# A change to a kernel

A Trainium2 kernel in raw Bass. Each change is traced through the code before it is run; then its result is given, and at the end why.

## The inputs

From the reference program:

~~~python
D_MODEL = 1024
BATCH = 1
SEQ = 512
DEPTH = 1
D_MIX = D_MODEL
D_CONV = D_MIX // 2
CONV_GROUPS = 8
CONV_GROUP_DIM = D_CONV // CONV_GROUPS
CONV_WIDTH = 3
GDN_HEADS = 4
GDN_HEAD_DIM = (D_MIX - D_CONV) // GDN_HEADS
GDN_WIDTH = GDN_HEADS * GDN_HEAD_DIM
GDN_CONV_WIDTH = 4
GDN_CHUNK = 64
D_FF = 2816
NORM_EPS = 1e-6
D_IN_PROJ = 3 * D_CONV + 4 * GDN_WIDTH + 2 * GDN_HEADS
DEPTH_2 = 2
N_A_LAYERS = DEPTH_2 // 2
N_B_LAYERS = DEPTH_2 - N_A_LAYERS
MEM_LEN = 256
MEM_HEADS = 4
MEM_HEAD_DIM = 64
MEM_W = MEM_HEADS * MEM_HEAD_DIM
MIX_W = D_MODEL
MAIN_W = MIX_W - MEM_W
GLA_HEADS = 4
GLA_DV = MAIN_W // GLA_HEADS
GLA_DK = GLA_DV // 2
GLA_RANK = 16
GLA_GATE_NORM = 16.0
GLA_CHUNK = 16
NSA_HEADS = 12
NSA_GROUPS = 4
NSA_HEAD_DIM = MAIN_W // NSA_HEADS
NSA_REP = NSA_HEADS // NSA_GROUPS
CMP_BLOCK = 32
CMP_STRIDE = 16
CMP_HIDDEN = 128
SEL_BLOCK = 64
SEL_TOPK = 16
WINDOW = 512
Q_BLOCK = 64
REL_BUCKETS = 32
REL_MAX_DIST = 128
FFN_DIM = 2816
EPS = 1e-6
def setup_inputs(seed=0):
    out = dict(first_inputs(seed))
    for name, value in second_inputs(seed + 1).items():
        if name != "x":
            out[name + "_2"] = value
    return out
def setup_inputs(seed=0):
    import zlib
    import numpy as np
    out = dict(_drawn_inputs(seed))
    spreads = {}
    factors = {'gdn_A_log': 2.868,
     'gdn_dt_bias': 8.0,
     'gdn_out_norm': 3.243,
     'norm_mix_2': 4.145,
     'norm_mem_2': 8.0,
     'norm_ffn_2': 4.966,
     'conv_b_2': 8.0,
     'gla_b_gate_2': 8.0,
     'gla_out_norm_2': 8.0,
     'kv_norm_2': 8.0,
     'cmp_pos_2': 16.49,
     'cmp_b1_2': 64.0,
     'cmp_b2_2': 200.0,
     'final_norm_2': 22.635,
     'rel_bias_2': 3.527}
    for name, (base, spread) in spreads.items():
        noise = np.random.default_rng([zlib.crc32(name.encode()), seed]).standard_normal(out[name].shape)
        drawn = base * np.exp(spread * noise) if base else spread * noise
        out[name] = jnp.asarray(drawn.astype(out[name].dtype))
    for name, factor in factors.items():
        out[name] = (out[name] * factor).astype(out[name].dtype)
    return out
~~~

## The kernel

This version passes the check below. Parts that the changes do not touch are left out, as marked.

~~~python
import concourse.bass as bass
import numpy as np
from concourse import mybir
from contextlib import ExitStack
ALU = mybir.AluOpType
ACT = mybir.ActivationFunctionType
AX = mybir.AxisListType.X
F32 = mybir.dt.float32
F32R = mybir.dt.float32r
I32 = mybir.dt.int32
P = 128
S = 512
D = 1024
KD = D // P
# ... lines 15 to 17 left out
M = 256
# ... lines 19 to 26 left out
        self.name, self.iters, self.panels, self.tiles, self.xs, self.need = name, iters, panels, tiles, xs, need
# ... lines 28 to 46 left out
            s.before = {t["bank"]: bank_last[t["bank"]] for t in s.tiles if t["bank"] in bank_last}
            for t, tile in enumerate(s.tiles):
                bank_last[tile["bank"]] = (tile["by"], self.evac(s, s.iters - 1, t))
# ... lines 50 to 90 left out
def build(nc, A, out):
    with ExitStack() as ctx:
        sems = {}
        def sem(name):
            if name not in sems:
                sems[name] = ctx.enter_context(nc.semaphore(name))
            return sems[name]
# ... lines 98 to 122 left out
        sg = region(6).rearrange("p (b s) -> p b s", s=S)
        cv = region(8).rearrange("p (b s) -> p b s", s=S)
        rows = region(9, 2).rearrange("p (t c) -> p t c", c=D)
        stage = region(13)[:, 0:NPT * P].rearrange("p (t c) -> p t c", c=P)
        bank = [ctx.enter_context(nc.psum_tensor(f"bank{b}", [P, S], F32)) for b in range(8)]
        def panel(w, k, c0, cols, step=0, row0=0, nrow=P, first=0, pitch=None):
            def src(i):
                at = c0 + i * step if step else c0
                return w[row0:row0 + k * nrow, bass.ds(at, cols)].rearrange("(k p) n -> p k n", p=nrow)
# ... lines 132 to 138 left out
        def down_stage(k, w, need):
# ... lines 140 to 146 left out
                tiles.append({"bank": m, "rows": P, "cols": S, "token": False, "by": "dve", "terms": terms})
            return Dense(f"ffn{k}_down", KD // 2, panels, tiles, (g,), need)
        def hidden(k):
            return ("cv_prod", NF * (k - 1) + CREDIT) if k >= 2 else None
# ... lines 151 to 158 left out
        def mem_stage(l):
            w = A["w_mem_kv_2"][l]
            tiles = [features(u, u, P, 0, by="act") for u in range(2)]
            for tile in tiles:
# ... lines 163 to 169 stand in the diff
        mem_sq = region(11).rearrange("p (k m) -> p k m", m=M)
        mixed = arena[:, 5 * R + R // 2:8 * R].rearrange("p (t s) -> p t s", s=S)
        XFILL = [8, 8, 8, 8, 8, 0, 8, 8, 8, 14, 8]
        def xfill(k):
            return ("x_ready", sum(XFILL[:k + 1]))
        w_mix = A["w_mix_in"][0]
        stages = ffn(0, A["ffn1_w_in"][0], A["ffn1_w_out"][0], 0)
        stages += [
            Dense("mix_ba", 1, [[panel(w_mix, KD, 7 * 512, 8)]],
# ... lines 179 to 182 left out
            out_stage("mix_out", A["w_mix_out"][0], 2)]
        stages += ffn(1, A["ffn2_w_in"][0], A["ffn2_w_out"][0], 3)
        w_gla = A["gla_w_in_2"][0]
        GQ, GK, GV, GG, GR, GM = 0, 384, 768, 1536, 2304, 2320
        stages += [
            mem_stage(0),
            Dense("gla_rest", 1, [[panel(w_gla, KD, GR, 16)]] + [[panel(w_gla, KD, GM + P * u, P)] for u in range(2)],
# ... lines 190 to 201 left out
            Dense("gla_out", 4, [p for j in range(2) for p in (
                                 [panel(A["w_out_2"][0], 8, P * j, P, 2 * P, nrow=96)],
                                 [panel(A["w_out_2"][0], 2, P * j, P, 2 * P, row0=768)])],
# ... lines 205 to 208 left out
        stages += ffn(2, A["w_up_2"][0], A["w_down_2"][0], 6)
        w_kv, w_nsa = A["w_kv_shared_2"], A["nsa_w_in_2"][0]
# ... lines 211 to 213 left out
        stages += [
            mem_stage(1),
            Dense("kv_f", 1, [[panel(w_kv, KD, c + P * u, P)] for c in (0, 256, 512, 1024) for u in range(2)],
# ... lines 217 to 221 left out
            Dense("nsa_q", 1, [head_pair(t) for t in range(6)],
# ... lines 223 to 227 left out
            out_stage("nsa_out", A["w_out_2"][1], 9)]
        stages += ffn(3, A["w_up_2"][1], A["w_down_2"][1], 10)
# ... lines 230 to 246 left out
        def load_panels(sp, name):
            s = plan.stages[name]
            def body(i):
                for j, dmas in enumerate(s.panels):
                    if not isinstance(i, int) or s.panel0 + i * len(s.panels) + j >= SLOTS:
                        before = plan.ahead(s, i, j, -SLOTS)
                        if before[0].split:
                            sp.wait_ge(sem("w_lo"), plan.split(*before))
                        else:
                            sp.wait_ge(sem("pe_segment"), plan.used(*before))
                    for nrow, first, shape, src in dmas:
# ... lines 258 to 264 left out
                        sp.dma_start(dst, src(i))\
                          .then_inc(sem(f"w_landed{s.slot[j]}"), 16)
            body(0)
            if s.iters > 1:
                with sp.Fori(1, s.iters) as i:
# ... lines 270 to 274 left out
        def split_hi(act, s, i, j):
# ... lines 276 to 280 left out
            nc.scalar.activation(wH[:, half_slot(s, i, j), 0:n], raw[:, k, 0:n], ACT.Copy).then_inc(sem("w_hi"), 1)
# ... lines 282 to 290 left out
        def split_ahead(act, s, i, j):
            if not isinstance(i, int):
                split_hi(act, *plan.ahead(s, i, j, 1))
            elif s.panel0 + i * len(s.panels) + j + 1 < plan.panels:
# ... lines 295 to 297 left out
        def split_lo(pool, name):
# ... lines 299 to 301 left out
            def body(i):
                for j in range(len(s.panels)):
                    k, h, n = s.slot[j], half_slot(s, i, j), extent(s, j)
                    pool.wait_ge(sem("w_hi"), plan.split(s, i, j))
# ... lines 306 to 315 stand in the diff
                pe.wait_ge(sem("evac_dve"), plan.evac(p, p.iters - 1, len(p.tiles) - 1))
            for by, value in s.before.values():
                pe.wait_ge(sem("evac_" + by), value)
            def body(i):
                seen = -1
                for t, tile in enumerate(s.tiles):
                    acc = bank[tile["bank"]]
                    earlier = [u for u in range(t) if s.tiles[u]["bank"] == tile["bank"]]
                    later = [u for u in range(t, len(s.tiles)) if s.tiles[u]["bank"] == tile["bank"]]
                    if earlier:
                        pe.wait_ge(sem("evac_" + s.tiles[earlier[-1]]["by"]), plan.evac(s, i, earlier[-1]))
                    elif s.iters > 1:
                        pe.wait_ge(sem("evac_" + s.tiles[later[-1]]["by"]), plan.evac(s, i - 1, later[-1]))
                    terms = tile["terms"]
                    for q, (j, nrow, first, width, x) in enumerate(terms):
                        if j > seen:
                            if s.split:
                                pe.wait_ge(sem("w_lo"), plan.split(s, i, j))
# ... lines 334 to 339 stand in the diff
                            if tile["token"]:
                                last = pe.matmul(acc[0:tile["rows"], 0:width], xh[0:nrow, x, tile["x"]], w,
                                                 start=a, stop=z)
# ... lines 343 to 384 left out
        def nothing(eng, s, i, t):
            pass
        def up_evac_act(act, s, i, t):
            if t < 2:
                act.wait_ge(sem("evac_dve"), plan.evac(s, i - 1, t + 2))
                act.wait_ge(sem("pe_segment"), plan.full(s, i, t))
                nc.scalar.activation(sg[:, t, :], bank[t][:], ACT.Silu).then_inc(sem("evac_act"), 1)
        def up_evac_dve(dve, s, i, t):
# ... lines 393 to 396 left out
            nc.vector.tensor_tensor(g[:, bass.ds(2 * i + t - 2, 1), :], bank[t][:].rearrange("p (o s) -> p o s", o=1),
                                    sg[:, t - 2:t - 1, :], ALU.mult).then_inc(sem("evac_dve"), 1)
        def residual(scale):
            def evac(dve, s, i, t):
                dve.wait_ge(sem("pe_segment"), plan.full(s, i, t))
                h = hT[:, bass.ds(len(s.tiles) * i + t, 1), :]
                b = bank[s.tiles[t]["bank"]][:].rearrange("p (o s) -> p o s", o=1)
                nc.vector.scalar_tensor_tensor(out=h, in0=b, scalar=scale, in1=h, op0=ALU.mult, op1=ALU.add)\
                  .then_inc(sem("evac_dve"), 1)
            return evac
        def norm_act(act, r, ready):
            for k in range(KD):
# ... lines 409 to 411 left out
                nc.scalar.activation(sq[:, k % 2, :], hT[:, k, :], ACT.Square).then_inc(sem("sq"), 1)
            act.wait_ge(sem("sq_summed"), r + 1)
            nc.scalar.activation(rstd[:], bank[7][:], ACT.Ln, bias=eps[:], scale=1.0 / D).then_inc(sem("rms"), 1)
            act.wait_ge(sem("rms"), 2 * r + 1)
            nc.scalar.activation(rstd[:], rstd[:], ACT.Exp, scale=-0.5).then_inc(sem("rms"), 1)
        def norm_pool(pool, r):
            for k in range(1, KD):
# ... lines 419 to 421 left out
                nc.gpsimd.tensor_tensor(rstd[:], sq[:, 0, :] if k == 1 else rstd[:], sq[:, k % 2, :], ALU.add)\
# ... lines 423 to 426 left out
        def norm_dve(dve, r):
            dve.wait_ge(sem("rms"), 2 * r + 2)
        def scaled_act(act, f, free=None):
            if free:
                act.wait_ge(sem("pe_segment"), free)
            for k in range(KD):
                act.wait_ge(sem("xn"), nfill(f) + k + 1)
                nc.scalar.activation(xH[:, k, :], xn[:, k % 2, :], ACT.Copy).then_inc(sem("x_hi"), 1)
# ... lines 435 to 450 left out
        def load_sp(sp):
            for name, (first, n) in PAR_AT.items():
# ... lines 453 to 457 left out
                while at < n:
                    tile, row = divmod(first + at, P)
                    k = min(n - at, P - row)
                    sp.dma_start(stage[row:row + k, tile, :], flat[at:at + k]).then_inc(sem("par_staged"), 16)
# ... lines 462 to 470 left out
        def turn(pe, o, i, k=P):
            return pe.transpose(o, i, ident[0:k, 0:k])
# ... lines 473 to 487 left out
        def load_act(act):
            act.sem_inc(sem("evac_act"), CREDIT_EV)
            for k in range(0, KD, 2):
                act.wait_ge(sem("x_turned"), k + 1)
                nc.scalar.activation(hT[:, k, :], bank[4 + k % 4][:], ACT.Copy).then_inc(sem("h_act"), 1)
        def load_dve(dve):
            dve.sem_inc(sem("evac_dve"), CREDIT_EV)
            dve.sem_inc(sem("pe_segment"), CREDIT_PE)
            dve.sem_inc(sem("cv_prod"), CREDIT)
# ... lines 497 to 512 left out
        BETA, GC, EG, BG, DL, GL = range(6)
# ... lines 514 to 534 left out
        def ba_evac_act(act, s, i, t):
# ... lines 536 to 538 left out
            else:
# ... lines 540 to 544 left out
                nc.scalar.activation(ab[:, 2, :], ab[:, 2, :], ACT.Exp, scale=-1.0).then_inc(sem("decay_act"), 1)
                act.wait_ge(sem("decay_act"), 3)
                nc.scalar.activation(ab[:, 2, :], ab[:, 2, :], ACT.Ln, bias=1.0).then_inc(sem("decay_act"), 1)
        def ba_evac_dve(dve, s, i, t):
# ... lines 549 to 557 left out
            nc.vector.scalar_tensor_tensor(out=ab[:, 1, :], in0=ab[:, 1, :], scalar=0.0, in1=ab[:, 2, :],
                                           op0=ALU.max, op1=ALU.add).then_inc(sem("decay_dve"), 1)
# ... lines 560 to 568 left out
        def in_evac(eng_name):
            def evac(eng, s, i, t):
# ... lines 571 to 575 left out
                if eng_name == "act":
                    nc.scalar.activation(o, b, ACT.Copy).then_inc(sem("evac_act"), 1)
# ... lines 578 to 580 left out
        def stage_end(name):
            s = plan.stages[name]
            ends = {}
            for t, tile in enumerate(s.tiles):
                ends[tile["by"]] = plan.evac(s, s.iters - 1, t)
            return [(sem("evac_" + by), v) for by, v in ends.items()]
# ... lines 587 to 589 left out
        def squares(act, n, src):
            if n >= 2:
                act.wait_ge(sem("sum_mix"), n - 1)
            nc.scalar.activation(sq[:, n % 2, :], src, ACT.Square).then_inc(sem("sq_mix"), 1)
        def inverse_root(act, n, tile):
            act.wait_ge(sem("norm_mix"), n + 1)
            nc.scalar.activation(tile, tile, ACT.Exp, scale=-0.5).then_inc(sem("inv_mix"), 1)
# ... lines 597 to 605 left out
        def gdn_act(act):
            wait_all(act, stage_end("mix_in"))
            for t in range(12):
                nc.scalar.activation(U[:, 28 + t, :], U[:, 12 + t, :], ACT.Copy,
                                     scale=column("gdn_conv_w", 36 + t)).then_inc(sem("qkv_tap"), 1)
                if t % 3 == 2:
                    c = t // 3
                    act.wait_ge(sem("sc_in"), c + 1)
                    nc.scalar.activation(U[:, 4 + c, :], U[:, 8 + c, :], ACT.Copy,
                                         scale=column("conv_short_w", 8 + c)).then_inc(sem("sc_tap"), 1)
            nc.scalar.activation(H4[:, Z], H4[:, Z], ACT.Silu).then_inc(sem("z_silu"), 1)
            for t in range(12):
                act.wait_ge(sem("qkv_conv"), 12 * (t // 4 + 1))
                nc.scalar.activation(U[:, 28 + t, :], U[:, 28 + t, :], ACT.Silu).then_inc(sem("qkv_silu"), 1)
# ... lines 620 to 638 left out
            for h in range(4):
                act.wait_ge(sem("gdn_sum"), h + 1)
                nc.scalar.activation(H4[:, GBC, h], bank[4 + h][:], ACT.Copy).then_inc(sem("gbc"), 1)
            act.wait_ge(sem("gdn_sum"), 9)
            nc.scalar.activation(col[:, BETA:GC + 1, :].rearrange("p a (h c) -> p a h c", h=4),
                                 bank[7][:, 0:32].rearrange("p (a c h) -> p a h c", a=2, c=4),
                                 ACT.Copy).then_inc(sem("cols"), 1)
# ... lines 646 to 657 left out
            for t in range(4):
                act.wait_ge(sem("sc_out"), t + 1)
                nc.scalar.activation(xH[:, t, :], U[:, t, :], ACT.Copy).then_inc(sem("x_hi"), 1)
            act.wait_ge(sem("cols"), 4)
            for h in range(4):
                act.wait_ge(sem("v_turned"), h + 1)
                for c in range(4):
                    nc.scalar.activation(B[:, V, 4 * h + c], bank[7][:, c * P:(c + 1) * P], ACT.Copy,
                                         scale=col[:, BETA, 4 * h + c:4 * h + c + 1]).then_inc(sem("vb"), 1)
# ... lines 667 to 671 left out
            for h in range(4):
                act.wait_ge(sem("uw_sum"), 4 + h + 1)
                nc.scalar.activation(H4[:, WT, h], bank[4 + h][:], ACT.Copy).then_inc(sem("wt"), 1)
# ... lines 675 to 687 left out
            for h in range(4):
                act.wait_ge(sem("gdn_out"), 4 + h + 1)
                nc.scalar.activation(xH[:, 4 + h, :], H4[:, OT, h], ACT.Copy).then_inc(sem("x_hi"), 1)
        def gdn_dve(dve):
            wait_all(dve, stage_end("mix_in"))
# ... lines 693 to 696 left out
            for g in range(3):
                for tap in range(1, 4):
                    for t in range(4 * g, 4 * g + 4):
# ... lines 700 to 702 left out
                        nc.vector.scalar_tensor_tensor(
                            out=U[:, 28 + t, tap:], in0=U[:, 12 + t, :S - tap],
                            scalar=column("gdn_conv_w", 12 * (3 - tap) + t), in1=U[:, 28 + t, tap:],
                            op0=ALU.mult, op1=ALU.add).then_inc(sem("qkv_conv"), 1)
                        n += 1
            for tap in range(1, 3):
                for t in range(4):
# ... lines 710 to 712 left out
                    nc.vector.scalar_tensor_tensor(
                        out=U[:, 4 + t, tap:], in0=U[:, 8 + t, :S - tap],
                        scalar=column("conv_short_w", 4 * (2 - tap) + t), in1=U[:, 4 + t, tap:],
                        op0=ALU.mult, op1=ALU.add).then_inc(sem("sc_conv"), 1)
# ... lines 717 to 788 left out
            for h in range(4):
                dve.wait_ge(sem("uw_sum"), h + 1)
                nc.vector.tensor_copy(H4[:, UU, h], bank[h][:]).then_inc(sem("uu"), 1)
            VN, ST = H4[:, T0], H4[:, T1]
            dve.wait_ge(sem("uw_sum"), 8)
            for c in range(TT):
# ... lines 795 to 805 left out
                for h in range(4):
# ... lines 807 to 809 left out
                    else:
                        if h == 0:
                            dve.wait_ge(sem("state"), 4 * c)
                        nc.vector.scalar_tensor_tensor(out=o, in0=ST[:, (c - 1) % 2, h * P:(h + 1) * P],
                                                       scalar=col[:, GL, 4 * h + c:4 * h + c + 1], in1=b,
                                                       op0=ALU.mult, op1=ALU.add).then_inc(sem("state"), 1)
# ... lines 816 to 839 left out
        def gdn_pe(pe):
            wait_all(pe, stage_end("mix_in"))
# ... lines 842 to 848 left out
            pe.wait_ge(sem("evac_act"), plan.evac(plan.stages["mix_ba"], 0, 0))
# ... lines 850 to 895 left out
            for n in range(1, LEVELS):
                pe.wait_ge(sem("nm"), n + 1)
                for g in range(4):
# ... lines 899 to 901 left out
                    elif n == 1:
# ... lines 903 to 925 left out
            for h in range(4):
# ... lines 927 to 929 left out
                last.then_inc(sem("uw_sum"), 1)
            for h in range(4):
# ... lines 932 to 934 left out
                last.then_inc(sem("uw_sum"), 1)
# ... lines 936 to 970 left out
        memT = region(7).rearrange("p (k m) -> p k m", m=M)
        mem_rows = region(9).rearrange("p (t c) -> p t c", c=D)
        mem_rstd = region(10)[:, 0:M]
        memK = region(6)[:, 1024:1536].rearrange("p (j m) -> p j m", m=M)
        memV = region(6)[:, 1536:2048].rearrange("p (t c) -> p t c", c=M)
        memQ = region(6)[:, 0:1024].rearrange("p (j s) -> p j s", s=S)
        def mem_load(sp, l, after):
# ... lines 978 to 1008 stand in the diff
                                               op0=ALU.mult, op1=ALU.mult).then_inc(sem("mem_dve"), 1)
        def copy_out(eng, by, dst, src, scale=1.0):
            if by == "act":
                nc.scalar.activation(dst, src, ACT.Copy, scale=scale).then_inc(sem("evac_act"), 1)
            elif scale == 1.0:
                nc.vector.tensor_copy(dst, src).then_inc(sem("evac_dve"), 1)
            else:
                nc.vector.tensor_scalar(dst, src, scale, None, ALU.mult).then_inc(sem("evac_dve"), 1)
        def evac_to(by, place):
            def evac(eng, s, i, t):
# ... lines 1019 to 1021 left out
                dst, nrow, ncol, scale = place(i, t)
                src = bank[s.tiles[t]["bank"]][0:nrow, 0:ncol]
                if len(dst.shape) == 3:
                    src = src.rearrange("p (o s) -> p o s", o=1)
                copy_out(eng, by, dst, src, scale)
            return evac
        def mem_place(i, t):
            return (memK[:, t, :], P, M, 1.0) if t < 2 else (memV[:, t - 2, :], P, M, 1.0)
        mem_p = region(10).rearrange("p (u m) -> p u m", m=M)
# ... lines 1031 to 1034 left out
        def mem_attn_pe(pe, l, first_wait):
            wait_all(pe, first_wait)
            for r in range(NROUND + 2):
                if r < NROUND:
                    j, tp = divmod(r, 2)
                    n = NROUND * l + r
                    for half in range(2):
# ... lines 1042 to 1044 left out
                        for t in range(2):
                            at = (2 * tp + t) * P
                            last = pe.matmul(bank[4 + half][:, t * M:(t + 1) * M], memQ[f, j, at:at + P],
# ... lines 1048 to 1078 left out
        def mem_attn_act(act, l, f, x0):
            for r in range(NROUND + 1):
                if r < NROUND:
                    n = NROUND * l + r
                    for half in range(2):
# ... lines 1084 to 1086 left out
                        for t in range(2):
                            u = 2 * half + t
                            nc.scalar.activation(mem_p[:, 4 * (r % 2) + u, :], bank[4 + half][:, t * M:(t + 1) * M],
                                                 ACT.Exp, bias=mstat[:, r % 2, 0, u:u + 1], scale=0.125,
# ... lines 1091 to 1100 left out
            for j in range(2):
                act.wait_ge(sem("m_out"), NROUND * l + 2 * j + 2)
                if l == 0:
                    nc.scalar.activation(mixed[:, x0 + j, :], bank[2 + j][:], ACT.Copy).then_inc(sem("mixed"), 1)
                    continue
                nc.scalar.activation(xH[:, x0 + j, :], bank[2 + j][:], ACT.Copy).then_inc(sem("x_hi"), 1)
# ... lines 1107 to 1156 left out
        def gate_pe(pe):
            pe.wait_ge(*stage_end("gla_rest")[0])
# ... lines 1159 to 1162 left out
        def gate_dve(dve):
            dve.wait_ge(sem("gate_landed"), 16 * 7)
            for h in range(NH):
                dve.wait_ge(sem("gate_sum"), h + 1)
                nc.vector.tensor_scalar(gb[:, h * S:(h + 1) * S], bank[4 + h][0:GDK, :], p96[:, 2 + h:3 + h], None,
                                        ALU.add).then_inc(sem("gate_dve"), 1)
# ... lines 1169 to 1178 left out
        def gate_act(act):
# ... lines 1180 to 1182 left out
            nc.scalar.activation(gx, gx, ACT.Exp, scale=-1.0).then_inc(sem("gate_act"), 1)
            act.wait_ge(sem("gate_act"), 2)
            nc.scalar.activation(gx, gx, ACT.Ln, bias=1.0).then_inc(sem("gate_act"), 1)
# ... lines 1186 to 1188 left out
        def gla_dve(dve):
            wait_all(dve, stage_end("gla_k") + stage_end("gla_q"))
# ... lines 1191 to 1235 left out
        def gla_act(act):
            for n in range(len(WIDTHS)):
                act.wait_ge(sem("lvl_x"), 2 * n + 2)
                nc.scalar.activation(gx, gx, ACT.Exp, scale=1.0 / 16).then_inc(sem("lvl_exp"), 1)
            for t in range(8):
                act.wait_ge(sem("go_sum"), t + 1)
                nc.scalar.activation(go[:, t, :], bank[t % 4][0:96, :], ACT.Copy).then_inc(sem("go"), 1)
# ... lines 1243 to 1245 left out
            for h in range(NH):
                act.wait_ge(sem("sum_mix"), 16 + 2 * h + 2)
                nc.scalar.activation(gn[:, h, :], bank[4 + h][0:96, :], ACT.Ln, bias=eps[0:96], scale=1.0 / GDV)\
# ... lines 1249 to 1251 left out
            nc.scalar.activation(region(2, 2)[0:96], region(2, 2)[0:96], ACT.Silu).then_inc(sem("gg_silu"), 1)
        def squares96(act, t):
            act.wait_ge(sem("sum_mix"), 16 + t - 1)
            nc.scalar.activation(sq[0:96, t % 2, :], go[:, t, :], ACT.Square).then_inc(sem("sq_mix"), 1)
        def gla_pe(pe):
            wait_all(pe, stage_end("gla_g") + stage_end("gla_v"))
            for n, w in enumerate(WIDTHS + [0]):
# ... lines 1259 to 1267 left out
                elif n == 1:
# ... lines 1269 to 1302 left out
        def gla_out_dve(dve):
            for t in range(8):
                dve.wait_ge(sem("inv_mix"), 16 + t // 2 + 1)
                nc.vector.scalar_tensor_tensor(out=go[:, t, :], in0=go[:, t, :], scalar=p96[:, t % 2:t % 2 + 1],
                                               in1=gn[:, t // 2, :], op0=ALU.mult, op1=ALU.mult)\
                  .then_inc(sem("go_out"), 1)
            dve.wait_ge(sem("gg_silu"), 1)
            for t in range(8):
                dve.wait_ge(sem("go_out"), t + 1)
                nc.vector.tensor_tensor(go[:, t, :], go[:, t, :], gg[:, t, :], ALU.mult).then_inc(sem("mixed"), 1)
        def conv_columns(s, i, t):
            l = int(s.name[3]) - 2
            f = NF * (t // 2) + 2 * i + t % 2
            w = PAR_AT["conv_w_2"][0] + 3 * 2 * NF * l
            b = PAR_AT["conv_b_2"][0] + 2 * NF * l
            return [par[:, bass.ds(w + 2 * NF * tap + f, 1)] for tap in range(3)] + [par[:, bass.ds(b + f, 1)]]
        def conv_evac_act(act, s, i, t):
# ... lines 1320 to 1331 stand in the diff
            w = conv_columns(s, i, t)
            k = conv_index(s, i)
            dve.wait_ge(sem("cv_tap"), 4 * k + t + 1)
            nc.vector.scalar_tensor_tensor(out=cv[:, t, 1:], in0=bank[t][:, :S - 1], scalar=w[1],
                                           in1=cv[:, t, 1:], op0=ALU.mult, op1=ALU.add).then_inc(sem("cv_mid"), 1)
            dve.wait_ge(sem("cv_mid"), 4 * k + t + 1)
            nc.vector.scalar_tensor_tensor(out=cv[:, t, 2:], in0=bank[t][:, :S - 2], scalar=w[0],
                                           in1=cv[:, t, 2:], op0=ALU.mult, op1=ALU.add)\
              .then_inc(sem("evac_dve"), 1)
            if t == 3:
# ... lines 1342 to 1349 stand in the diff
        kcT = misc[:, 1200:1262].rearrange("p (g n) -> p g n", n=31)
        vc = misc[0:31, 1280:1536].rearrange("p (g d) -> p g d", d=64)
        hid = misc[:, 1536:1784].rearrange("p (j g n) -> p j g n", j=2, n=31)
# ... lines 1353 to 1394 left out
        def rel_sp(sp):
            sp.wait_ge(*stage_end("ffn2_down")[0])
            sp.dma_start(tbl, A["rel_bias_2"]).then_inc(sem("nsa_small"), 16)
            for j in range(2):
                sp.dma_start(pos[:, j, :], A["cmp_pos_2"][j]).then_inc(sem("nsa_small"), 16)
                sp.dma_start(cw2[:, j, :], A["cmp_w2_2"][j]).then_inc(sem("nsa_small"), 16)
                sp.dma_start(b2[64 * j:64 * j + 64, 0:1], A["cmp_b2_2"][0].rearrange("(p o) -> p o", o=1))\
                  .then_inc(sem("nsa_small"), 16)
# ... lines 1403 to 1409 stand in the diff
                sp.dma_start(w1[j][64 * half:64 * half + 64], A["cmp_w1_2"][j].rearrange("(q d) n -> d q n", d=64))\
                  .then_inc(sem("w1_landed"), 16)
# ... lines 1412 to 1415 left out
        def skew_pool(pool):
            pool.wait_ge(sem("c_dve"), 2)
            for h in range(AH):
                if h >= 2:
                    pool.wait_ge(sem("tab_sum"), 2 * (h - 1))
                pool.dma_start(skew[h % 2], bass.AP(rel_dram.tensor, 1024 * h, [[1, P], [1, TW]]))\
                  .then_inc(sem(f"skew{h % 2}"), 16)
        def rel_pe(pe):
            pe.wait_ge(sem("nsa_small"), 16 * 8)
            wait_all(pe, stage_end("kv_t") + stage_end("kv_f"))
            turn(pe, bank[4][0:AH, 0:32], tbl, 32)
# ... lines 1427 to 1441 left out
        def cmp_pe(pe):
            pe.wait_ge(sem("w1_landed"), 64)
            pe.wait_ge(sem("pre"), 4)
            wait_all(pe, stage_end("nsa_q") + stage_end("nsa_g"))
# ... lines 1446 to 1464 left out
        def pos_dve(dve):
            wait_all(dve, stage_end("kv_f"))
            dve.wait_ge(sem("small_t"), 2)
            for j in range(2):
                for u, o in ((1, pre2), (0, pre)):
                    p16 = posT[:, j, 16 * u:16 * u + 16].unsqueeze(1).broadcast_to([P, S // 16, 16])
                    for t in (2 * j, 2 * j + 1):
                        last = nc.vector.tensor_tensor(o[:, t, :].rearrange("p (n q) -> p n q", q=16),
                                                       pre[:, t, :].rearrange("p (n q) -> p n q", q=16), p16, ALU.add)
                    last.then_inc(sem("pre"), 1)
                    dve.wait_ge(sem("pre"), 2 * j + 2 - u)
        def cmp_dve(dve):
            dve.wait_ge(sem("c_pe"), 5)
            nc.vector.tensor_scalar(kcT[:], bank[3][:, 0:2 * NCMP].rearrange("p (g n) -> p g n", n=NCMP),
                                    b2[:, 0:1], None, ALU.add).then_inc(sem("c_dve"), 1)
# ... lines 1480 to 1482 left out
        def cmp_act(act):
            for j in range(2):
                for half in range(2):
                    act.wait_ge(sem("c_pe"), 2 * j + half + 1)
                    nc.scalar.activation(hid[:, j, half:4:2, :], bank[1 + 4 * j + half][:, 0:2 * NCMP]
                                         .rearrange("p (g n) -> p g n", n=NCMP), ACT.Silu,
                                         bias=column("cmp_b1_2", j)).then_inc(sem("c_hid"), 1)
# ... lines 1490 to 1510 left out
        def attend_pe(pe):
            wait_all(pe, stage_end("nsa_q") + stage_end("nsa_g"))
# ... lines 1513 to 1638 left out
        def attend_act(act):
            for m in range(len(items) + 3):
                if m < len(items):
# ... lines 1642 to 1652 left out
                    for u, x in enumerate(cut):
                        last = nc.scalar.activation(pbuf[m % 3][:, x], pbuf[m % 3][:, x], ACT.Exp,
                                                    bias=nstat[:, m % 3, 1, u:u + 1],
# ... lines 1656 to 1659 left out
                if 2 <= m <= len(items) + 1:
# ... lines 1661 to 1666 left out
                    nc.scalar.activation(ptb[q % 2][0:r, x], bank[5][0:r, x], ACT.Copy).then_inc(sem("n_pts"), 1)
# ... lines 1668 to 1670 left out
        def upper_act(act, h):
            f = slice(64 * (h % 2), 64 * (h % 2) + 64)
            act.wait_ge(sem("n_out"), 5 * (h + 1))
            nc.scalar.activation(xH[f, h // 2, :], bank[7][f, :], ACT.Copy).then_inc(sem("x_hi"), 1)
# ... lines 1675 to 1683 left out
        def rows_out(eng, k):
# ... lines 1685 to 1688 left out
            else:
                nc.scalar.activation(o, b, ACT.Copy).then_inc(sem("rows_act"), 1)
        def result_pe(pe):
            wait_all(pe, stage_end("ffn3_down"))
            for k in range(KD):
# ... lines 1694 to 1696 left out
                for t in range(TT):
                    last = turn(pe, bank[k % 4][:, t * P:(t + 1) * P], xn[:, k % 2, t * P:(t + 1) * P])
# ... lines 1699 to 1703 left out
        def result_sp(sp):
            sp.wait_ge(sem("rows_act"), KD // 2)
            sp.wait_ge(sem("rows_dve"), KD // 2)
            sp.dma_start(out[0].rearrange("(t p) c -> p t c", p=P), rows[:, :, :]).then_inc(sem("stored"), 16)
            sp.wait_ge(sem("stored"), 16)
# ... lines 1709 to 1711 left out
        def _(sp):
            sp.dma_start(rows[:, :, :], A["x"][0].rearrange("(t p) c -> p t c", p=P)).then_inc(sem("x_landed"), 16)
            load_sp(sp)
            for i, name in enumerate(("gdn_A_log", "gdn_dt_bias")):
                sp.dma_start(hv[:, i:i + 1], A[name][0].rearrange("(p o) -> p o", o=1)).then_inc(sem("hv_landed"), 16)
            sp.dma_start(gate_up[:], A["gla_w_gate_up_2"][0]).then_inc(sem("gate_landed"), 16)
            for c in range(6):
                name, k = ("gla_out_norm_2", c) if c < 2 else ("gla_b_gate_2", c - 2)
# ... lines 1720 to 1730 stand in the diff
                if s.name == "kv_f":
                    w1_sp(sp, 1)
            result_sp(sp)
        @nc_block.gpsimd
        def _(pool):
            constants_pool(pool)
            norm_pool(pool, 0)
            split_lo(pool, "ffn0_up")
            constants2_pool(pool)
            norm_pool(pool, 1)
            split_lo(pool, "mix_ba")
            split_lo(pool, "mix_in")
            gdn_pool(pool)
            split_lo(pool, "mix_out")
            norm_pool(pool, 2)
            split_lo(pool, "ffn1_up")
            norm_pool(pool, 3)
            pool.wait_ge(sem("h_final"), KD)
            norm_pool(pool, 4)
            for name in ("gla_rest", "gla_q", "gla_k", "gla_v", "gla_g"):
                split_lo(pool, name)
            wait_all(pool, stage_end("gla_g"))
            nc.gpsimd.memset(AD[:], 0.0).then_inc(sem("ad_zero"), 1)
            norm_pool(pool, 5)
            split_lo(pool, "ffn2_up")
            norm_pool(pool, 6)
            for name in ("kv_f", "kv_t", "nsa_q", "nsa_g"):
                split_lo(pool, name)
            nc.gpsimd.memset(mirror[:], 0.0).then_inc(sem("mirror"), 1)
# ... lines 1760 to 1766 left out
            split_lo(pool, "ffn3_up")
            norm_pool(pool, 8)
        @nc_block.scalar
        def _(act):
            load_act(act)
            split_first(act, "ffn0_up")
            norm_act(act, 0, h_loaded)
            scaled_act(act, 0)
            dense_act(act, "ffn0_up", up_evac_act)
            dense_act(act, "ffn0_down", nothing)
            split_first(act, "mix_ba")
            norm_act(act, 1, h_from("ffn0_down"))
            scaled_act(act, 1)
            dense_act(act, "mix_ba", ba_evac_act)
            dense_act(act, "mix_in", in_evac("act"))
            gdn_act(act)
            dense_act(act, "mix_out", nothing)
# ... lines 1784 to 1792 stand in the diff
            split_first(act, "gla_rest")
            dense_act(act, "gla_rest", evac_to("act", rest_place))
            gate_act(act)
# ... lines 1796 to 1798 left out
            dense_act(act, "gla_g", evac_to("act", lambda i, t: (gg[:, bass.ds(4 * i + t, 1), :], 96, S, 1.0)))
            mem_attn_act(act, 0, 5, 8)
            gla_act(act)
            dense_act(act, "gla_out", nothing)
            split_first(act, "ffn2_up")
# ... lines 1804 to 1813 stand in the diff
            dense_act(act, "kv_t", evac_to("act", kvt_place))
            scaled_act(act, 8, plan.full(plan.stages["kv_t"], 0, 7))
            dense_act(act, "nsa_q", evac_to("act", aq_place))
# ... lines 1817 to 1823 left out
            dense_act(act, "ffn3_up", conv_evac_act)
# ... lines 1825 to 1828 left out
        def _(dve):
# ... lines 1830 to 1832 left out
            dense_dve(dve, "ffn0_up", up_evac_dve)
# ... lines 1834 to 1836 left out
            dense_dve(dve, "mix_ba", ba_evac_dve)
            dense_dve(dve, "mix_in", in_evac("dve"))
            gdn_dve(dve)
# ... lines 1840 to 1850 stand in the diff
            dense_dve(dve, "gla_rest", evac_to("dve", rest_place))
            gate_dve(dve)
            dense_dve(dve, "gla_k", evac_to("dve", lambda i, t: (gk[:, t, :], 96, S, 1.0)))
            dense_dve(dve, "gla_v", evac_to("dve", v_place))
            mem_attn_dve(dve, 0, 5, 8, xbase(5))
            gla_dve(dve)
            gla_out_dve(dve)
# ... lines 1858 to 1868 stand in the diff
            scaled_dve(dve, 8, "norm_mix_2", KD)
            dense_dve(dve, "nsa_q", evac_to("dve", aq_place))
# ... lines 1871 to 1879 left out
            dense_dve(dve, "ffn3_up", conv_evac_dve)
# ... lines 1881 to 1884 left out
        def _(pe):
            load_pe(pe)
            norm_pe(pe, 0)
            dense_pe(pe, "ffn0_up")
            dense_pe(pe, "ffn0_down")
            norm_pe(pe, 1)
            dense_pe(pe, "mix_ba")
            dense_pe(pe, "mix_in")
# ... lines 1893 to 1902 stand in the diff
            gate_pe(pe)
            dense_pe(pe, "gla_q")
            dense_pe(pe, "gla_k")
            dense_pe(pe, "gla_v")
            dense_pe(pe, "gla_g")
            mem_attn_pe(pe, 0, stage_end("mem0_kv") + stage_end("gla_rest") + stage_end("gla_g") + stage_end("gla_v"))
# ... lines 1909 to 1918 stand in the diff
            rel_pe(pe)
            dense_pe(pe, "nsa_q")
            dense_pe(pe, "nsa_g")
            cmp_pe(pe)
            mem_attn_pe(pe, 1, stage_end("mem1_kv") + stage_end("nsa_q") + stage_end("nsa_g") + [(sem("c_dve"), 2)])
# ... lines 1924 to 1926 left out
            dense_pe(pe, "ffn3_up")
# ... lines 1928 to 1945 left out
~~~

## The check

Each version is built for the chip and then run in the instruction-level simulator with its race detector on. The run must end, and the outputs must be finite and agree with the reference within bounds. A version can fail by a data race, a semaphore race, a deadlock, NaN or inf, wrong values, a read of memory that it has not written, or a refusal by the build. The simulator fills memory that was never written with NaN and refuses most reads of bytes that still belong to an earlier tile.

## Change 1, to the kernel above

~~~diff
--- before.py
+++ after.py
@@ -163,7 +163,7 @@
                 tile["cols"] = M
             return Dense(f"mem{l}_kv", 1, [[panel(w, KD, P * u, P)] for u in range(2)] + halves_of(w, M, M),
                          tiles + [tokens(2 + u, 2, M, u, by="dve") for u in range(2)],
-                         (mem_sq,), ("mem_dve", KD * (l + 1)))
+                         (mem_sq,), ("mem_dve", 13 * (l + 1)))
         def out_stage(name, w, f):
             return Dense(name, 2, [[panel(w, KD, P * j, P, 4 * P)] for j in range(4)],
                          [features(b, b, P, 0) for b in range(4)], (xH, xL), xfill(f))
@@ -306,10 +306,14 @@
                     nc.gpsimd.tensor_tensor(wL[:, h, 0:n], raw[:, k, 0:n], wH[:, h, 0:n].bitcast(F32), ALU.subtract)\
                       .then_inc(sem("w_lo"), 1)
             rounds(pool, s, body)
+        GRADUAL = ("ffn0_up", "mix_ba", "ffn1_up", "gla_rest", "ffn2_up", "kv_f", "nsa_q", "ffn3_up")
         def dense_pe(pe, name):
             s = plan.stages[name]
             xh, xl = s.xs[0], s.xs[-1]
-            if s.need:
+            gradual = name in GRADUAL
+            if gradual:
+                pass
+            elif s.need:
                 pe.wait_ge(sem(s.need[0]), s.need[1])
             else:
                 p = plan.order[plan.order.index(s) - 1]
@@ -334,6 +338,8 @@
                             else:
                                 pe.wait_ge(sem(f"w_landed{s.slot[j]}"), plan.landed(s, i, j))
                             seen = j
+                        if gradual and t == 0:
+                            pe.wait_ge(sem(s.need[0]), s.need[1] - KD + x + 1)
                         a, z = q == 0, q == len(terms) - 1
                         if not s.split:
                             w = raw[0:nrow, s.slot[j], first:first + width]
@@ -978,31 +984,35 @@
             sp.wait_ge(*after)
             sp.dma_start(mem_rows, A["mem_2"][0].rearrange("(t p) c -> p t c", p=P))\
               .then_inc(sem("mem_landed"), 16)
-        def mem_pe(pe, l):
+        MEMB = (4, 5, 6, 7)
+        def mem_turn_pe(pe, l, r):
             pe.wait_ge(sem("mem_landed"), 16 * (l + 1))
+            pe.wait_ge(sem("rms"), 2 * r + 1)
             for b in range(4):
                 for u in range(4):
                     k, t = 2 * b + u // 2, u % 2
-                    last = turn(pe, bank[b][:, u * P:(u + 1) * P], mem_rows[:, t, k * P:(k + 1) * P])
+                    last = turn(pe, bank[MEMB[b]][:, u * P:(u + 1) * P], mem_rows[:, t, k * P:(k + 1) * P])
                 last.then_inc(sem("mem_pe"), 1)
-            pe.wait_ge(sem("mem_act"), 7 * l + 5)
+        def mem_sum_pe(pe, l):
+            pe.wait_ge(sem("mem_dve"), 13 * l + 5)
             for k in range(KD):
                 last = pe.matmul(bank[4][:, 0:M], ones[:], mem_sq[:, k, :], start=k == 0, stop=k == KD - 1)
             last.then_inc(sem("mem_pe"), 1)
-        def mem_act(act, l):
+        def mem_turn_dve(dve, l):
             for b in range(4):
-                act.wait_ge(sem("mem_pe"), 5 * l + b + 1)
-                nc.scalar.activation(memT[:, 2 * b:2 * b + 2, :], bank[b][:].rearrange("p (k m) -> p k m", m=M),
-                                     ACT.Copy).then_inc(sem("mem_act"), 1)
-            act.wait_ge(sem("mem_act"), 7 * l + 4)
-            nc.scalar.activation(mem_sq[:], memT[:], ACT.Square).then_inc(sem("mem_act"), 1)
+                dve.wait_ge(sem("mem_pe"), 5 * l + b + 1)
+                nc.vector.tensor_copy(memT[:, 2 * b:2 * b + 2, :], bank[MEMB[b]][:].rearrange("p (k m) -> p k m", m=M))\
+                  .then_inc(sem("mem_dve"), 1)
+            dve.wait_ge(sem("mem_dve"), 13 * l + 4)
+            nc.vector.tensor_tensor(mem_sq[:], memT[:], memT[:], ALU.mult).then_inc(sem("mem_dve"), 1)
+        def mem_norm_act(act, l):
             act.wait_ge(sem("mem_pe"), 5 * l + 5)
             nc.scalar.activation(mem_rstd, bank[4][:, 0:M], ACT.Ln, bias=eps[:], scale=1.0 / D)\
               .then_inc(sem("mem_act"), 1)
-            act.wait_ge(sem("mem_act"), 7 * l + 6)
+            act.wait_ge(sem("mem_act"), 2 * l + 1)
             nc.scalar.activation(mem_rstd, mem_rstd, ACT.Exp, scale=-0.5).then_inc(sem("mem_act"), 1)
-        def mem_dve(dve, l):
-            dve.wait_ge(sem("mem_act"), 7 * l + 7)
+        def mem_norm_dve(dve, l):
+            dve.wait_ge(sem("mem_act"), 2 * l + 2)
             for k in range(KD):
                 nc.vector.scalar_tensor_tensor(out=mem_sq[:, k, :], in0=memT[:, k, :],
                                                scalar=column("norm_mem_2", KD * l + k), in1=mem_rstd,
@@ -1320,12 +1330,12 @@
             w = conv_columns(s, i, t)
             act.wait_ge(sem("pe_segment"), plan.full(s, i, t))
             act.wait_ge(sem("cv_prod"), 2 * conv_index(s, i) + CREDIT)
-            nc.scalar.activation(cv[:, t, :], bank[t][:], ACT.Identity, bias=w[3], scale=w[2])\
+            nc.scalar.activation(cv[:, t, :], bank[t][:], ACT.Copy, scale=w[2])\
               .then_inc(sem("cv_tap"), 1)
             if t == 2:
                 for u in range(2):
                     act.wait_ge(sem("evac_dve"), plan.evac(s, i, u))
-                    nc.scalar.activation(sg[:, u, :], cv[:, u, :], ACT.Silu).then_inc(sem("cv_silu"), 1)
+                    nc.scalar.activation(sg[:, u, :], cv[:, u, :], ACT.Silu, bias=conv_columns(s, i, u)[3]).then_inc(sem("cv_silu"), 1)
         def conv_index(s, i):
             return NF // 2 * (int(s.name[3]) - 2) + i
         def conv_evac_dve(dve, s, i, t):
@@ -1342,8 +1352,9 @@
                 for u in range(2):
                     dve.wait_ge(sem("cv_silu"), 2 * k + u + 1)
                     dve.wait_ge(sem("evac_dve"), plan.evac(s, i, u + 2))
-                    nc.vector.tensor_tensor(g[:, bass.ds(2 * i + u, 1), :], cv[:, 2 + u:3 + u, :], sg[:, u:u + 1, :],
-                                            ALU.mult).then_inc(sem("cv_prod"), 1)
+                    nc.vector.scalar_tensor_tensor(out=g[:, bass.ds(2 * i + u, 1), :], in0=cv[:, 2 + u:3 + u, :],
+                                                   scalar=conv_columns(s, i, u + 2)[3], in1=sg[:, u:u + 1, :],
+                                                   op0=ALU.add, op1=ALU.mult).then_inc(sem("cv_prod"), 1)
         aq = region(0, 2)[:, 0:3072].rearrange("p (t s) -> p t s", s=S)
         misc = region(1)
         gates = misc[:, 1024:1168].rearrange("p (t c) -> p t c", c=36)
@@ -1403,7 +1414,7 @@
             sp.dma_start(b2[0:1, 1:65], A["cmp_b2_2"][1:2]).then_inc(sem("nsa_small"), 16)
         def w1_sp(sp, j):
             if j == 0:
-                sp.wait_ge(sem("mem_dve"), 2 * KD)
+                sp.wait_ge(sem("mem_dve"), 26)
             else:
                 wait_all(sp, stage_end("mem1_kv"))
             for half in range(2):
@@ -1720,11 +1731,11 @@
                 sp.dma_start(p96[:, c:c + 1], A[name][0, 96 * k:96 * (k + 1)].rearrange("(p o) -> p o", o=1))\
                   .then_inc(sem("gate_landed"), 16)
             for s in plan.order:
+                if s.name == "mix_out":
+                    mem_load(sp, 0, (sem("uw_sum"), 4))
+                if s.name == "gla_out":
+                    mem_load(sp, 1, (sem("go_out"), 8))
                 load_panels(sp, s.name)
-                if s.name == "ffn1_up":
-                    mem_load(sp, 0, stage_end("mix_out")[0])
-                if s.name == "ffn2_up":
-                    mem_load(sp, 1, stage_end("gla_out")[0])
                 if s.name == "mem1_kv":
                     rel_sp(sp)
                     w1_sp(sp, 0)
@@ -1784,9 +1795,9 @@
             norm_act(act, 2, h_from("mix_out"))
             scaled_act(act, 3)
             dense_act(act, "ffn1_up", up_evac_act)
+            mem_norm_act(act, 0)
             dense_act(act, "ffn1_down", nothing)
             norm_act(act, 3, h_from("ffn1_down"))
-            mem_act(act, 0)
             norm_act(act, 4, lambda k: (sem("h_final"), k + 1))
             scaled_act(act, 4)
             dense_act(act, "mem0_kv", evac_to("act", mem_place))
@@ -1804,10 +1815,10 @@
             norm_act(act, 5, h_from("gla_out"))
             scaled_act(act, 6)
             dense_act(act, "ffn2_up", conv_evac_act)
+            mem_norm_act(act, 1)
             dense_act(act, "ffn2_down", nothing)
             norm_act(act, 6, h_from("ffn2_down"))
             scaled_act(act, 7)
-            mem_act(act, 1)
             dense_act(act, "mem1_kv", evac_to("act", mem_place))
             split_first(act, "kv_f")
             dense_act(act, "kv_f", evac_to("act", kv_place))
@@ -1840,11 +1851,12 @@
             dense_dve(dve, "mix_out", residual(1.0))
             norm_dve(dve, 2)
             scaled_dve(dve, 3, "ffn2_norm")
+            mem_turn_dve(dve, 0)
             dense_dve(dve, "ffn1_up", up_evac_dve)
+            mem_norm_dve(dve, 0)
             dense_dve(dve, "ffn1_down", residual(0.5))
             norm_dve(dve, 3)
             final_dve(dve)
-            mem_dve(dve, 0)
             norm_dve(dve, 4)
             scaled_dve(dve, 4, "norm_mix_2")
             dense_dve(dve, "mem0_kv", evac_to("dve", mem_place))
@@ -1858,11 +1870,12 @@
             dense_dve(dve, "gla_out", residual(1.0))
             norm_dve(dve, 5)
             scaled_dve(dve, 6, "norm_ffn_2")
+            mem_turn_dve(dve, 1)
             dense_dve(dve, "ffn2_up", conv_evac_dve)
+            mem_norm_dve(dve, 1)
             dense_dve(dve, "ffn2_down", residual(1.0))
             norm_dve(dve, 6)
             scaled_dve(dve, 7, "kv_norm_2")
-            mem_dve(dve, 1)
             dense_dve(dve, "mem1_kv", evac_to("dve", mem_place))
             dense_dve(dve, "kv_f", evac_to("dve", kv_place))
             dense_dve(dve, "kv_t", evac_to("dve", kvt_place))
@@ -1893,10 +1906,11 @@
             gdn_pe(pe)
             dense_pe(pe, "mix_out")
             norm_pe(pe, 2)
+            mem_turn_pe(pe, 0, 2)
             dense_pe(pe, "ffn1_up")
+            mem_sum_pe(pe, 0)
             dense_pe(pe, "ffn1_down")
             norm_pe(pe, 3)
-            mem_pe(pe, 0)
             norm_pe(pe, 4)
             dense_pe(pe, "mem0_kv")
             dense_pe(pe, "gla_rest")
@@ -1909,10 +1923,11 @@
             gla_pe(pe)
             dense_pe(pe, "gla_out")
             norm_pe(pe, 5)
+            mem_turn_pe(pe, 1, 5)
             dense_pe(pe, "ffn2_up")
+            mem_sum_pe(pe, 1)
             dense_pe(pe, "ffn2_down")
             norm_pe(pe, 6)
-            mem_pe(pe, 1)
             dense_pe(pe, "mem1_kv")
             dense_pe(pe, "kv_f")
             dense_pe(pe, "kv_t")
~~~

### Trace

1. Hunks in order.
- `mem_stage`: need becomes `("mem_dve", 13 * (l + 1))`.
- `dense_pe`: eight GRADUAL stages drop the opening wait and gain a wait per x-tile on `s.need` at `t == 0`.
- Memory normalisation: transposes move to banks 4..7, copy and square move from ScalarE to VectorE, and `mem_act` falls to 2 per layer. Buffers are `memT` (region 7), `mem_sq` (11), `mem_rows` (9) and `mem_rstd` (10).
- Conv: bias moves from the tap into Silu and the final product (`cv`, `sg`, `g`).
- `w1_sp`: threshold 26.
- SP loop: `mem_load(sp, 0, (sem("uw_sum"), 4))` before the panels of `mix_out`, and `mem_load(sp, 1, (sem("go_out"), 8))` before those of `gla_out`.
- ScalarE, VectorE and PE programs: the memory pieces move around `ffn1_up` and `ffn2_up`.

2. Counts. `mem_turn_dve` gives 4 copies and 1 square, and `mem_norm_dve` gives KD = 8: 13 per layer. Need is 13 for l=0 and 26 for l=1, and `w1_sp` waits 26. Inside a layer the square waits 13l+4, the PE sum waits 13l+5, Ln waits `mem_pe` 5l+5, Exp waits `mem_act` 2l+1, and VectorE waits 2l+2. `mem_pe` gives 4 + 1 = 5. All agree.

3. Does the gradual wait let a matmul read x too early? Fill 0 needs 8: the waits are 8-8+x+1 = 1 for x=0, 4 for x=3 and 8 for x=7. Fill 8 (`nsa_q`, if line 221 onward names that fill): 40+0+8+8+8 = 64, so 57..64. Fill 10 ends at 86, so 79..86. The wait stands before the matmul of the same term, and tile 0 runs through all x, so later tiles are covered by PE's own earlier waits. The bodies that raise `x_ready` are left out, but the thresholds fit a one-per-tile count. Waits on `s.before` stay.

4. Banks 4..7 for the transposes: does bank 7 collide with the norm? `norm_act` reads `bank[7]` in Ln and raises `rms` to 2r+1; `mem_turn_pe` waits exactly `2 * r + 1` with r=2 and r=5. The up stage uses banks 0..3 (`bank[t]`, t<4). The sum into bank 4 waits for `mem_dve` 13l+5, after the four copies have read. Ln reads bank 4 before `mem_sq` is overwritten by `mem_norm_dve`. These close by the waits.

5. Operands. `tensor_tensor(mem_sq[:], memT[:], memT[:])` takes two SBUF inputs with one start quadrant. `tensor_copy` from PSUM has one PSUM input, which the Trainium skill's PSUM page allows VectorE. Conv: tap gives w2·b, the two later terms add, Silu adds the bias of its half, and `(cv + b) * sg` adds the other half's. Algebra equals the old form. Bias columns use indices f for u and u+2, matching tiles 0,1 and 2,3. Closed.

6. `mem_rows` in region 9 at the second load: its old wait was the end of `gla_out`, now `go_out` 8. Which GLA array lies in region 9 is left out. That hunk is settled only as far as SP order: `gla_out` panels are delayed until `go_out` reaches 8. Does anything before `go_out` need a `gla_out` panel? ScalarE calls `split_first(act, "ffn2_up")` after `gla_out`, which points to `gla_out` being an unsplit stage, so no ScalarE split of its panels lies ahead. PE reads those panels only in `dense_pe(pe, "gla_out")`, after `gla_pe`. No cycle.

7. The same question for the first load: SP now stands at `sp.wait_ge(*after)` with `uw_sum` ≥ 4 before `load_panels(sp, "mix_out")`. SP's program is one stream, so no panel of `mix_out` is issued until then. Who needs one earlier?

8. `mix_out` is built with `(xH, xL)`, two x operands, like the split up stages. The pool runs `split_lo(pool, "mix_out")`, which waits `pool.wait_ge(sem("w_hi"), plan.split(s, i, j))`, so some ScalarE instruction must make `w_hi` for its panel 0. The ScalarE program reads `dense_act(act, "mix_in", in_evac("act"))`, `gdn_act(act)`, `dense_act(act, "mix_out", nothing)`: no `split_first` there. The printed `split_first` calls are for `ffn0_up`, `mix_ba`, `gla_rest`, `ffn2_up` and `kv_f`: the very first stage, and those following `ffn0_down`, `mem0_kv`, `gla_out` and `mem1_kv`, stages with a single x operand or of the unsplit kind.

9. So the first panel of a split stage following a split stage comes from `split_ahead`. Its test is `elif s.panel0 + i * len(s.panels) + j + 1 < plan.panels`: the bound is the whole plan's panel count, not the stage's. At the last panel of `mix_in` the next panel is panel 0 of `mix_out`. `split_hi` there reads `raw[:, k, 0:n]`, data that must be waited for on `w_landed`; the wait line itself (276 to 280) and lines 295 to 297 are left out.

10. Follow the cycle. ScalarE, inside `dense_act("mix_in")`, splits panel 0 of `mix_out` and needs its landing. The landing needs SP to pass `uw_sum` ≥ 4. `uw_sum` is raised by `gdn_pe`, after `wait_all(pe, stage_end("mix_in"))` and the chain that reads `gbc`, `cols` and `vb`. Those are written in `gdn_act`, which stands behind `dense_act("mix_in")` in ScalarE's program. The PSUM page of the Trainium skill says the ScalarE queue is strict FIFO, so `gdn_act` cannot overtake. Nobody in SP → ScalarE → PE → SP can move.

11. Could prefetch have landed the panel earlier? In the old order SP ran from `load_panels("mix_in")` straight into `mix_out`, limited only by free slots. Now the wait precedes even the first `mix_out` descriptor, so no. Could a hidden `split_first` inside `gdn_act` serve instead? Its gaps (620 to 638, 646 to 657, 667 to 671, 675 to 687) are not visible, but the placement of the printed calls and the plan-wide bound speak against it.

12. Weighing. Counts, banks, gradual waits and conv algebra close. Region reuse at the two early loads rests on left-out layout. The fault met first is the SP wait for `uw_sum` ahead of `mix_out`'s panels, while ScalarE's look-ahead at the end of `mix_in` needs the first of them before `gdn_act`. It holds on every schedule if the look-ahead crosses stages as its bound says. The forecast is a deadlock.

Verdict before the run: it deadlocks (chance of passing: 23 in 100).

### Result

The version deadlocked.

~~~text
DeadlockException: Deadlock detected!
simulate(): machine quiescent with 44 timeline(s) still parked — deadlock:
  core 0 I-1099: parked on SemWait { wait: SyncWait { sync_type: semaphore, id: 128, ant_name: Some("dec_exp"), wait_mode: sem_ge_imm, wait_value: Some(1), wait_reg: None }, receive_overhead_ns: 35 }
  core 0 I-1787: parked on SemWait { wait: SyncWait { sync_type: semaphore, id: 105, ant_name: Some("w_landed1"), wait_mode: sem_ge_imm, wait_value: Some(432), wait_reg: None }, receive_overhead_ns: 4 }
  core 0 I-276: parked on SemWait { wait: SyncWait { sync_type: semaphore, id: 110, ant_name: Some("uw_sum"), wait_mode: sem_ge_imm, wait_value: Some(4), wait_reg: None }, receive_overhead_ns: 0 }
  core 0 I-3956: parked on SemWait { wait: SyncWait { sync_type: semaphore, id: 151, ant_name: Some("qkv_tap"), wait_mode: sem_ge_imm, wait_value: Some(1), wait_reg: None }, receive_overhead_ns: 7 }
[cut]
~~~

## Trying a fix

Steps 8 to 10 found this. I-276 is parked on "uw_sum" 4, SP's wait in `mem_load(sp, 0, ...)`; I-1787 on "w_landed1" 432, likely the look-ahead split. I-3956 lacks even "qkv_tap" 1, `gdn_act`'s first increment. The message is cut. The `mix_out` panels must be issued before that wait.

~~~diff
--- before.py
+++ after.py
@@ -1732,9 +1732,9 @@
                   .then_inc(sem("gate_landed"), 16)
             for s in plan.order:
-                if s.name == "mix_out":
-                    mem_load(sp, 0, (sem("uw_sum"), 4))
                 if s.name == "gla_out":
                     mem_load(sp, 1, (sem("go_out"), 8))
                 load_panels(sp, s.name)
+                if s.name == "mix_out":
+                    mem_load(sp, 0, (sem("uw_sum"), 4))
                 if s.name == "mem1_kv":
                     rel_sp(sp)
~~~

SP now issues the `mix_out` panels first, so ScalarE's look-ahead can land and `gdn_act` can start. The later `ffn1_up` panels are needed only once `gdn_pe` has raised `uw_sum`. No count changes. The `gla_out` load stays, since that stage is likely unsplit. What remains is region 9: a left-out GDN access after `uw_sum` 4 would race with the load, and the deadlock hid everything later. The ordering argument outweighs these risks. Chance of passing: 73 in 100.

The patched version passed the check.

The run bears out the cure: with the `mix_out` panels issued first, the cycle is gone, though the patched version was not run on a chip. The threshold and destination stay. Given up is the first load's place ahead of those panels: their slot waits may hold it beyond `uw_sum` 4. SP's `go_out` wait passes where it stands. The owner of I-1787 and the unsplit `gla_out` were guesses at left-out lines, marked as likely.

## Why change 1 failed

Each engine's program meets its waits in order, so a wait on SP also holds back every panel load behind it. That rule comes from the code. The old order protected these lines: SP waited on `stage_end("mix_out")` only after `load_panels` of `ffn1_up`. A chip would hang too; the Trainium skill's page on debugging hangs lists unsatisfiable semaphore waits as a cause.

The trace in hindsight. Steps 9 and 10 decided it and hold: the plan-wide bound, then the cycle SP → ScalarE → PE → SP. Recounted: 13 `mem_dve` increments per layer, 5 `mem_pe`, 2 `mem_act`; fill 8 totals 64 and fill 10 totals 86. Step 9's landing wait and step 11's dismissal of a hidden `split_first` rested on left-out lines; the message supports both. The patched version keeps both thresholds, the gradual waits, the banks and the conv form. It leaves SP's second wait ahead of the `gla_out` panels, so its pass bears out step 6's finding of no cycle there, and under the check the second load's reuse of region 9 as well. The first load now stands behind the `mix_out` panels, and `SLOTS` is left out, so the run does not show that region 9 is free as soon as `uw_sum` reaches 4.

To carry over. When a wait is put into an in-order queue that feeds prefetched panels, check whether another engine's look-ahead needs a panel queued behind that wait before it can do the work the wait depends on.
